# A change to a kernel

A Trainium2 kernel in Tile. Each change is traced through the code before it is run; then its result is given, and at the end why.

## The inputs

From the reference program:

~~~python
D_MODEL = 1024
BATCH = 1
SEQ = 2048
DEPTH = 1
HEAD_DIM = 64
MIX_WIDTH = D_MODEL
FOX_HEADS = (MIX_WIDTH // 2) // HEAD_DIM
SWA_Q_HEADS = (MIX_WIDTH // 2) // HEAD_DIM
SWA_KV_HEADS = 2
SWA_GROUP = SWA_Q_HEADS // SWA_KV_HEADS
WINDOW = 128
Q_BLOCK = 128
ROPE_THETA = 10000.0
RMS_EPS = 1e-6
FOX_W = FOX_HEADS * HEAD_DIM
SWA_W = SWA_Q_HEADS * HEAD_DIM
SWA_KV_W = SWA_KV_HEADS * HEAD_DIM
IN_SIZES = (FOX_W, FOX_W, FOX_W, FOX_HEADS, FOX_W, SWA_W, SWA_KV_W, SWA_KV_W, SWA_W)
IN_WIDTH = FOX_W * 4 + FOX_HEADS + SWA_W * 2 + SWA_KV_W * 2
kernel_name = "hybrid_fox_swa_sink_parallel_heads"
_drawn_inputs = setup_inputs
def setup_inputs(seed: int = 0) -> dict:
    key = jax.random.key(seed)
    ks = jax.random.split(key, 12)
    x = jax.random.normal(ks[0], (BATCH, SEQ, D_MODEL), jnp.float32)
    c = jax.random.normal(ks[1], (BATCH, D_MODEL), jnp.float32)
    positions = jnp.broadcast_to(jnp.arange(SEQ, dtype=jnp.int32)[None, :], (BATCH, SEQ))
    w_ada = jax.random.normal(ks[2], (DEPTH, D_MODEL, 3 * D_MODEL), jnp.float32) * (0.5 * D_MODEL ** -0.5)
    b_ada = jax.random.normal(ks[3], (DEPTH, 3 * D_MODEL), jnp.float32) * 0.02
    g_pre = 1.0 + 0.1 * jax.random.normal(ks[4], (DEPTH, D_MODEL), jnp.float32)
    w_in = jax.random.normal(ks[5], (DEPTH, D_MODEL, IN_WIDTH), jnp.float32) * D_MODEL ** -0.5
    b_fgate = jax.random.uniform(ks[6], (DEPTH, FOX_HEADS), jnp.float32, 1.0, 4.0)
    sinks = jax.random.normal(ks[7], (DEPTH, SWA_Q_HEADS), jnp.float32)
    w_out = jax.random.normal(ks[8], (DEPTH, MIX_WIDTH, D_MODEL), jnp.float32) * MIX_WIDTH ** -0.5
    g_post = 1.0 + 0.1 * jax.random.normal(ks[9], (DEPTH, D_MODEL), jnp.float32)
    return {"x": x, "c": c, "positions": positions, "w_ada": w_ada, "b_ada": b_ada,
            "g_pre": g_pre, "w_in": w_in, "b_fgate": b_fgate, "sinks": sinks,
            "w_out": w_out, "g_post": g_post}
def setup_inputs(seed=0):
    import zlib
    import numpy as np
    out = dict(_drawn_inputs(seed))
    spreads = {}
    factors = {'sinks': 8.0}
    for name, (base, spread) in spreads.items():
        noise = np.random.default_rng([zlib.crc32(name.encode()), seed]).standard_normal(out[name].shape)
        drawn = base * np.exp(spread * noise) if base else spread * noise
        out[name] = __import__('jax').numpy.asarray(drawn.astype(out[name].dtype))
    for name, factor in factors.items():
        out[name] = (out[name] * factor).astype(out[name].dtype)
    return out
~~~

## The kernel

This version passes the check below. Parts that the changes do not touch are left out, as marked.

~~~python
import math
from contextlib import ExitStack
import concourse.bass as bass
import concourse.tile as tile
from concourse import mybir
from concourse.bass_isa import ReduceOp
from concourse.masks import make_identity
from concourse._compat import with_exitstack
F32 = mybir.dt.float32
F16 = mybir.dt.float16
BF16 = mybir.dt.bfloat16
I32 = mybir.dt.int32
# ... lines 13 to 15 left out
P = 128
S = 2048
D = 1024
KT = D // P
NB = S // P
CH = 512
NCH = S // CH
HALF = 1024
EPS = 1e-6
PS_SCALE = 2.0 ** -25
NEG = -1.0e30
VB = P + 8
# ... lines 28 to 30 left out
XM, XR, VW = 66, 69, 129
# ... lines 32 to 52 left out
):
    nc = tc.nc
    V, A, G, PE, SP = nc.vector, nc.scalar, nc.gpsimd, nc.tensor, nc.sync
# ... lines 56 to 59 left out
    dram = ctx.enter_context(tc.tile_pool(name="dram", bufs=1, space=DRAM))
    bkx = ExitStack()
    ps_bk = bkx.enter_context(tc.tile_pool(name="ps_bk", bufs=1, space=PSUM, reuse_waits="tile"))
    psx = ExitStack()
    ps_x = psx.enter_context(tc.tile_pool(name="ps_x", bufs=5, space=PSUM, reuse_waits="tile"))
    const = ctx.enter_context(tc.tile_pool(name="const", bufs=1))
    small = ctx.enter_context(tc.tile_pool(name="small", bufs=4))
    o_d = [dram.tile([CH, D], F32, name="o_d0")] + [dram.tile([4, 2, P, D], F16, name=f"o_d{t}") for t in range(1, NCH)]
# ... lines 68 to 71 left out
    def pow2_floor(dst, src, bits_tag):
        t = sm(1, bits_tag)
        V.tensor_scalar(t[:], src, 1.0e-30, None, op0=ALU.max)
        V.tensor_scalar(dst.bitcast(I32), t[:].bitcast(I32), 0x7F800000, None, op0=ALU.bitwise_and)
    def rsqrt_mean(dst, ss, n):
        for _ in rsqrt_parts(dst, ss, n):
            pass
    def rsqrt_parts(dst, ss, n, more=None):
# ... lines 80 to 89 left out
        for it in range(3):
# ... lines 91 to 97 left out
            y2 = dst if it == 2 else sm(n, "rs_y")
            V.scalar_tensor_tensor(y2[:], t[:], 1.5, y[:], op0=ALU.add, op1=ALU.mult)
            y = y2
    def root_scale(dst, ss):
        h = small.tile([P, 1], I32, tag="rs_h", name="sc_h")
        V.tensor_scalar(h[:], ss.bitcast(I32), 1, None, op0=ALU.logical_shift_right)
        V.tensor_scalar(dst.bitcast(I32), h[:], -1, 0x5F3759DF + (15 << 23), op0=ALU.mult, op1=ALU.add)
    right = ExitStack()
    hpx = ExitStack()
    hlate = ctx.enter_context(tc.tile_pool(name="hlate", bufs=1))
    hpool = hpx.enter_context(tc.tile_pool(name="hpool", bufs=1))
    wpool = right.enter_context(tc.tile_pool(name="wpool", bufs=2, side="right"))
    wpq = right.enter_context(tc.tile_pool(name="wpq", bufs=1, side="right"))
    mxp = right.enter_context(tc.tile_pool(name="mxp", bufs=3, side="right"))
    early = ExitStack()
    def early_pool(name, bufs):
        return early.enter_context(tc.tile_pool(name=name, bufs=bufs, side="right", reuse_waits="tile"))
# ... lines 115 to 117 left out
    swc = swx.enter_context(tc.tile_pool(name="swc", bufs=1))
    hT = [(hpool if i < 2 else hlate).tile([P, 2, KT, CH], F16, name=f"hT{i}") for i in range(NCH)]
# ... lines 120 to 126 left out
    identh = const.tile([P, P], F16, name="identh")
# ... lines 128 to 149 left out
    bk = [ps_bk.tile([P, CH], F32, name=f"bk{n}") for n in range(3)]
    held, order_ = set(), [0, 1, 2]
    def bank(hold=False):
        n = next(n for n in order_ if n not in held)
        order_.remove(n)
        order_.append(n)
        if hold:
            held.add(n)
        return n
    def release(n):
        held.discard(n)
        order_.remove(n)
        order_.append(n)
# ... lines 163 to 170 left out
    wq = {}
    kaps_seen = []
    first = ("kb", "vb", "zb0")
    def w_load(key, pieces, eng=None):
        width = VB if key == "vb" else P
        raw = (vbw if key == "vb" else wpool).tile([P, KT, width], F32, tag="wraw", name=f"wr_{key}")
# ... lines 177 to 180 left out
        wq[key] = [raw]
    def w_max(key):
        mx = sm(1, "w_mx")
        V.tensor_reduce(mx[:], wq[key][0][:], axis=AX.XY, op=ALU.max, apply_absolute_value=True)
# ... lines 185 to 187 left out
        wq[key].append(md)
    def w_back(key):
        mxr = mxp.tile([P, P], F32, tag="mxr", name="mxr")
        G.dma_start(mxr[:], wq[key].pop().rearrange("p o -> (p o)").partition_broadcast(P))
        wq[key].append(mxr)
    def w_scale(key):
        floor = key[:2] == "qk"
        raw, mxr = wq[key]
        if key in first:
            mx2 = mxr
        else:
            mx2 = sm(1, "w_mx2")
            V.tensor_reduce(mx2[:], mxr[:], axis=AX.X, op=ALU.max)
        pw = sm(1, "w_pw")
        pow2_floor(pw[:], mx2[:], "w_p2")
        if floor:
            V.tensor_tensor(pw[:], pw[:], pfl[:], op=ALU.max)
        sw = sm(1, "w_sw")
        V.reciprocal(sw[:], pw[:])
        V.tensor_scalar(sw[:], sw[:], 2.0 ** 14, None, op0=ALU.mult)
        wq[key] = [raw, pw, sw]
    def w_high(key):
# ... lines 210 to 216 stand in the diff
        raw, pw, sw, whl = wq[key]
        ks = slice(KT * part // parts, KT * (part + 1) // parts)
        V.scalar_tensor_tensor(whl[:, 1, ks], raw[:, ks], sw[:], whl[:, 0, ks], op0=ALU.mult, op1=ALU.subtract)
        if part == parts - 1:
            wq[key] = whl
            pws[key] = pw
    def w_split(key):
        w_scale(key)
        w_high(key)
        w_low(key, 0, 1)
    def o_store(on, pool, ci, rows_, cols_, eng, lag):
        if ci == 0:
            eng.dma_start(o_d[0][rows_, cols_].rearrange("(u p) c -> p u c", p=P), on)
            return
        u0, u1 = rows_.start // P, rows_.stop // P
        oh = pool.tile([P, u1 - u0, 2, on.shape[-1]], F16, tag="oh", name="oh")
        def low():
            V.tensor_tensor(oh[:, :, 1], on, oh[:, :, 0], op=ALU.subtract)
            eng.dma_start(o_d[ci][u0:u1, :, :, cols_].rearrange("u n p c -> p (u n) c"),
# ... lines 236 to 241 stand in the diff
        return const.tile([P, 1], F32, name=name)
    def w_done(key):
        kind, j = key[:2], key[2:]
        pw = pws[key]
        if kind == "qk":
            kap = kappa(pw, key)
            scl[key] = col(f"scl_{key}")
            V.tensor_scalar(scl[key][:], kap[:], kap[:], 0.125, op0=ALU.mult, op1=ALU.mult)
            isc[key] = col(f"isc_{key}")
            V.reciprocal(isc[key][:], scl[key][:])
        elif kind == "qb":
            kap = kappa(pw, key)
            scl[key] = col(f"scl_{key}")
            V.tensor_scalar(scl[key][:], kap[:], kaps["kb"][:], 0.125, op0=ALU.mult, op1=ALU.mult)
        elif kind == "va":
            kaps[key] = kappa(pw, key)
        else:
            czs[key] = col(f"cz_{key}")
            V.tensor_scalar(czs[key][:], pw[:], pH[:], 2.0 ** -29, op0=ALU.mult, op1=ALU.mult)
            n = int(j) + (4 if kind == "zb" else 0)
            V.tensor_tensor(fac8[:, n:n + 1], kaps["vb" if kind == "zb" else f"va{j}"][:], czs[key][:], op=ALU.mult)
    def pieces(key):
        kind, j = key[:2], int(key[2:] or 0)
        if kind == "vb":
            return [(OFF_VB, P), (OFF_FA, 8)]
        if kind == "qk":
            return [(OFF_QA + j * 64, 64), (OFF_KA + j * 64, 64)]
        return [({"qb": OFF_QB, "kb": OFF_KB, "va": OFF_VA, "za": OFF_ZA, "zb": OFF_ZB}[kind] + j * P, P)]
    def proj_units(key, ci, evac):
        st_ = {}
        def unit(k):
            if k == 0:
                st_[0] = bank(True)
            whl, ps = wq[key], bk[st_[0]][:]
            for n, (a, b) in enumerate(((0, 0), (0, 1), (1, 0))):
                PE.matmul(ps, whl[:, a, k, :], hT[ci][:, b, k, :],
                          start=(k == 0 and n == 0), stop=(k == KT - 1 and n == 2))
# ... lines 279 to 306 stand in the diff
            def mul():
                V.scalar_tensor_tensor(t[:], t[:], 1.0, ps, op0=ALU.add, op1=ALU.mult)
                free()
                G.dma_start(z_d[kt, :, ci * CH:(ci + 1) * CH], t[:])
            after(1, lambda: A.activation(t[:], ps, AF.Tanh, scale=czs[key][:]))
            after(2, mul)
        return evac
    xt, rstd, xlate = {}, {}, {}
    def load_x(t):
        if t // 4 == 1:
            xt[t] = hT[3][:, (t % 4) // 2, 4 * (t % 2):4 * (t % 2) + 4, :].rearrange("p k n -> p (k n)").bitcast(F32)
        else:
            xt[t] = (xlate["pool"] if t >= 12 else xin).tile([P, D], F32, tag="xt", name=f"xt{t}")[:]
        SP.dma_start(xt[t], xs[t * P:(t + 1) * P, :])
    def squares(ci, us=range(4)):
        if ci not in rstd:
            rstd[ci] = sm(4, "ss"), sm(4, "rst")
        for u in us:
            junk = hst.tile([P, D], BF16, tag="junk", name="junk", bufs=1)
            A.activation(junk[:], xt[ci * 4 + u], AF.Square, accum_out=rstd[ci][0][:, u:u + 1])
    def root(ci):
        ss, rst = rstd[ci]
        rsqrt_mean(rst, ss[:], 4)
    def normal(ci, us=range(4)):
        for u in us:
# ... lines 332 to 336 left out
    def turn(ci, k):
        px = ps_x.tile([P, CH], F32, tag="x", name="px")
        for u in range(4):
            PE.transpose(px[:, u * P:(u + 1) * P], xt[ci * 4 + u][:, k * P:(k + 1) * P], ident[:])
        hf = hst.tile([P, CH], F32, tag="hf", name="hf")
        hi, lo = hT[ci][:, 0, k, :], hT[ci][:, 1, k, :]
        def scaled():
            for dst in ([hi] if k % 2 == 0 else []) + [hf[:]]:
                A.activation(dst, px[:], AF.Identity, scale=Gp[:, k:k + 1], bias=Shp[:, k:k + 1])
        def split():
            if k % 2:
                V.tensor_copy(hi, hf[:])
            V.tensor_tensor(lo, hf[:], hi, op=ALU.subtract)
# ... lines 350 to 354 left out
    def spread(g):
        gr, gc = slice(32 * g, 32 * g + 32), slice(g * CH, (g + 1) * CH)
        for r in range(4):
            rr = slice(32 * r, 32 * r + 32)
# ... lines 359 to 361 left out
    st = start.enter_context(tc.tile_pool(name="start", bufs=1, reuse_waits="tile"))
    wad = start.enter_context(tc.tile_pool(name="wad", bufs=8, reuse_waits="tile"))
    with tc.manual_schedule():
# ... lines 365 to 383 left out
        for key in first[:2]:
# ... lines 385 to 389 left out
        PE.transpose(bk[0][:, :P], rows[:], ident[:])
        cols = st.tile([P, 40], F32, name="cols")
        V.tensor_copy(cols[:], bk[0][:, :40])
# ... lines 393 to 399 left out
        pm = {1: [ps_x.tile([P, CH], F32, tag="x", name="pm") for _ in range(2)], 0: [bk[1], bk[2]]}
        acc = [st.tile([P, D], F32, name=f"acc{n}") for n in range(2)]
        def ada_mm(half, lhsT, rows_, begin, end):
            for n in range(2):
                PE.matmul(pm[half][n][:], lhsT, rows_[:, n * CH:(n + 1) * CH], start=begin, stop=end)
# ... lines 405 to 414 left out
        def ada_col(half, dst):
            for n in range(2):
# ... lines 417 to 419 left out
                V.tensor_reduce(dst[:, 4 * n:4 * n + 4], dg, axis=AX.X, op=ALU.add)
# ... lines 421 to 480 left out
        for n, key in enumerate(first[:2]):
            V.tensor_reduce(mx3[:, n:n + 1], wq[key][0][:], axis=AX.XY, op=ALU.max, apply_absolute_value=True)
        PE.transpose(bk[0][0:2, 0:P], mx3[:], ident[:])
# ... lines 484 to 487 left out
        V.tensor_reduce(m3[:], bk[0][0:2, 0:P], axis=AX.X, op=ALU.max)
        dg3 = st.tile([2, 2], F32, name="dg3")
        V.tensor_scalar(dg3[:], ident[0:2, 0:2], m3[:], None, op0=ALU.mult)
        PE.matmul(bk[0][:, P:P + 2], ones[0:2, :], dg3[:], start=True, stop=True)
# ... lines 492 to 496 left out
        V.tensor_copy(mxs[:, 0:2], bk[0][:, P:P + 2])
        for n, key in enumerate(first[:2]):
            wq[key].append(mxs[:, n:n + 1])
        w_scale("kb")
        w_scale("vb")
        w_high("kb")
        w_high("vb")
# ... lines 504 to 515 left out
        w_low("kb", 0, 1)
        w_low("vb", 0, 1)
# ... lines 518 to 529 left out
        PE.transpose(bk[0][0:1, 0:P], bmx[:], ident[:])
        bm = st.tile([1, 1], F32, name="bm")
        V.tensor_reduce(bm[:], bk[0][0:1, 0:P], axis=AX.X, op=ALU.max)
        PE.matmul(bk[0][:, P:P + 1], ones[0:1, :], bm[:], start=True, stop=True)
        pow2_floor(pH[:], bk[0][:, P:P + 1], "p2t")
# ... lines 535 to 539 left out
        root1 = rsqrt_parts(rstd[1][1], rstd[1][0][:], 4)
        for k in range(KT):
            turned[k][0]()
            turned[k][1]()
            if k >= 2:
                next(root1, None)
            if k + 5 < KT:
                turned.append(turn(0, k + 5))
        V.tensor_reduce(mxs[:, 2:3], wq["zb0"][0][:], axis=AX.XY, op=ALU.max, apply_absolute_value=True)
        for key in ("kb", "vb"):
            kaps[key] = kappa(pws[key], key)
        V.tensor_scalar(kf[:], kaps["vb"][:], PS_SCALE, None, op0=ALU.mult)
        normal(1, (0, 1))
        spread(0)
        for t in range(8, 12):
            load_x(t)
    start.close()
    fx, abp = {}, None
    def open_fox():
        nonlocal abp
        xlx.close()
        abp = swa_pool("abp", 4)
# ... lines 562 to 567 stand in the diff
        fx["crow"] = fxv.tile([P, P], F16, name="crow")
        for ap, val in ((vt[:, :, :, 64:65], 1.0), (cst[:], 0.0), (fx["lk"][:], 0.0), (fx["lq"][0][:], 0.0),
                        (fx["lq"][1][:], 0.0), (cst[:, 64:65], XA), (cst[:, 65:66], XB),
                        (cst[:, 66:67], XA), (cst[:, 67:68], XB), (cst[:, 68:69], XC)):
            V.memset(ap, val)
    def const_turn():
# ... lines 574 to 583 stand in the diff
    op_ = swa_pool("op", 3)
    onp = swa_pool("onp", 2)
    stp = swa_pool("stp", 2)
    kvp = swa_pool("kvp", 1)
    swt = swa_pool("swt", 1)
    fap = swa_pool("fap", 1)
    xlx = ExitStack()
    xlate["pool"] = xlx.enter_context(tc.tile_pool(name="xlate", bufs=4, reuse_waits="tile"))
    fl = fap.tile([P, NB, 8], F32, name="fl")
    kst = [kvp.tile([P, 2, S], F16, name=f"kst{g}") for g in range(2)]
    vb = kvp.tile([P, NB, 2, P], F16, name="vb")
    def evac_rope(ci, finish, pool):
        cols_ = slice(ci * CH, (ci + 1) * CH)
        def evac(ps, free):
            qf = swt.tile([P, CH], F32, tag="qf", name="qf")
            qs = swt.tile([P, CH], F32, tag="qs", name="qs")
            qc = op_.tile([P, CH], F32, tag="tz", name="qc")
            stg = (pool or abp).tile([P, 2, CH], F16, tag="st", name="stb")
            def copy():
                A.activation(qf[:], ps, AF.Copy, scale=PS_SCALE)
                for r in range(4):
                    SP.dma_start(qs[32 * r:32 * r + 32, :], qf[32 * (r ^ 1):32 * (r ^ 1) + 32, :])
            def cos():
                V.scalar_tensor_tensor(qc[:], ps, PS_SCALE, cosT[:, cols_], op0=ALU.mult, op1=ALU.mult)
# ... lines 608 to 620 left out
    def kb_units(ci):
        cols_ = slice(ci * CH, (ci + 1) * CH)
# ... lines 623 to 626 left out
        return proj_units("kb", ci, evac_rope(ci, finish, stp))
    def vb_units(ci):
        st_ = {}
        def unit(n_):
            u = n_ // 2
            if n_ % 4 == 0:
                st_[u // 2] = bank(True)
            whl, o = wq["vb"], (u % 2) * VB
            ps = bk[st_[u // 2]][:, o:o + VB]
            for k in range(4 * (n_ % 2), 4 * (n_ % 2) + 4):
                for n, (a, b) in enumerate(((0, 0), (1, 0), (0, 1))):
                    PE.matmul(ps, hT[ci][:, a, k, u * P:(u + 1) * P], whl[:, b, k, :],
                              start=(k == 0 and n == 0), stop=(k == KT - 1 and n == 2))
            if n_ % 4 == 3:
                t0, n = 4 * ci + 2 * (u // 2), st_[u // 2]
                ps2 = bk[n][:, 0:2 * VB].rearrange("p (t c) -> p t c", t=2)
                def high():
                    for h in range(2):
                        A.activation(vb[:, t0:t0 + 2, h, 0:64], ps2[:, :, 64 * h:64 * h + 64], AF.Copy, scale=PS_SCALE)
                def low():
                    for h in range(2):
                        V.scalar_tensor_tensor(vb[:, t0:t0 + 2, h, 64:128], ps2[:, :, 64 * h:64 * h + 64], PS_SCALE,
                                               vb[:, t0:t0 + 2, h, 0:64], op0=ALU.mult, op1=ALU.subtract)
                    V.scalar_tensor_tensor(fl[:, t0:t0 + 2, :], ps2[:, :, P:VB], kf[:],
                                           bfg[:].unsqueeze(1).broadcast_to([P, 2, 8]), op0=ALU.mult, op1=ALU.add)
                    release(n)
                after(1, high)
                after(2, low)
        return [lambda n=n: unit(n) for n in range(8)]
    def gates():
# ... lines 657 to 665 left out
        def sums():
            lsf = nf[:].rearrange("p t h -> p (t h)")
            held_ = bank(True)
            pc = bk[held_][:]
            PE.matmul(pc[:, 0:P], triu[:], lsf, start=True, stop=True)
            PE.matmul(pc[:, P:2 * P], ones[:], lsf, start=True, stop=True)
# ... lines 672 to 674 left out
            release(held_)
# ... lines 676 to 693 left out
        fx["sums"] = sums()
    ab = {}
    def qb_units(j, ci):
        def finish(stg):
            ab[j, ci] = stg
        return proj_units(f"qb{j}", ci, evac_rope(ci, finish, None))
    class Pair:
        def __init__(self, j, i):
            self.j, self.i, self.g = j, i, j // 2
            self.blocks = [(i + e, max(i + e - 1, 0), 1 + min(i + e, 1)) for e in range(2)]
            self.at = [0, 2 * self.blocks[0][2]]
            self.nt = 2 * sum(b[2] for b in self.blocks)
        def scores(self):
            self.pss = ps_s.tile([P, 2, CH], F32, tag="s", name="pss")
            q = ab[self.j, self.i // 4]
            for e, (i, k0, nk) in enumerate(self.blocks):
                qo, o = (i % 4) * P, e * 2 * P
                for n, (a, b) in enumerate(((0, 0), (0, 1), (1, 0))):
                    for h in range(2):
                        r = slice(64 * h, 64 * h + 64)
                        PE.matmul(self.pss[:, h, o:o + nk * P], q[r, a, qo:qo + P],
# ... lines 715 to 729 left out
        def exps(self):
            self.rs = sm(4, "b_rs")
            for e, (i, k0, nk) in enumerate(self.blocks):
                for h in range(2):
                    p, c = self.sm_[:, e, h, :nk * P + 1], slice(2 * e + h, 2 * e + h + 1)
                    A.activation(p, p, AF.Exp, bias=self.nb[:, c], accum_out=self.rs[:, c])
        def turn(self):
            nt = self.nt
            px = ps_t.tile([P, 8, P], F32, tag="t", name="pxb")
            for e, (i, k0, nk) in enumerate(self.blocks):
                for h in range(2):
                    for b in range(nk):
                        PE.transpose(px[:, self.at[e] + h * nk + b, :], self.sm_[:, e, h, b * P:(b + 1) * P], ident[:])
            self.ptt = ptp.tile([P, 2, 8, P], F16, tag="pt", name="ptb")
            hi, lo = self.ptt[:, 0, 0:nt, :], self.ptt[:, 1, 0:nt, :]
            def low():
                V.tensor_tensor(lo, px[:, 0:nt, :], hi, op=ALU.subtract)
                self.rinv = sm(4, "b_ri")
                V.reciprocal(self.rinv[:], self.rs[:])
            after(1, lambda: A.activation(hi, px[:, 0:nt, :], AF.Copy))
            after(2, low)
        def pv(self):
            j, i = self.j, self.i
            po = ps_pv.tile([P, 4, 64], F32, tag="pv", name="pob")
            for e, (i_, k0, nk) in enumerate(self.blocks):
                for h in range(2):
                    for b in range(nk):
                        for n, (pp_, vv) in enumerate(((0, 0), (0, 1), (1, 0))):
                            PE.matmul(po[:, 2 * e + h, :], self.ptt[:, pp_, self.at[e] + h * nk + b, :],
                                      vb[:, k0 + b, self.g, 64 * vv:64 * vv + 64],
                                      start=(b == 0 and n == 0), stop=(b == nk - 1 and n == 2))
            def out_():
                on = onp.tile([P, 2, P], F32, tag="on", name="on")
                V.tensor_tensor(on[:].rearrange("p e (h d) -> p (e h) d", h=2), po[:],
                                self.rinv[:].unsqueeze(2).broadcast_to([P, 4, 64]), op=ALU.mult)
                o_store(on[:], onp, i // 4, slice((i % 4) * P, (i % 4 + 2) * P), slice((4 + j) * P, (5 + j) * P), G, 1)
# ... lines 766 to 772 stand in the diff
                                           (9, lambda: w_high(key)), (7, lambda: w_low(key, 0)),
# ... lines 774 to 779 stand in the diff
                    if n >= 3:
                        events.setdefault((13, 13, 14, 15, 16)[n - 3], []).append(f)
                else:
                    events.setdefault(max(at - lead, n), []).append(f)
        if key not in pkeys:
            pkeys.append(key)
# ... lines 786 to 795 stand in the diff
        PE.transpose(bk[2][0:1, 0:P], mxs[:, 2:3], ident[:])
        V.tensor_reduce(mz[:], bk[2][0:1, 0:P], axis=AX.X, op=ALU.max)
    def z_all():
        PE.matmul(bk[2][:, P:P + 1], ones[0:1, :], mz[:], start=True, stop=True)
        V.tensor_copy(mxs[:, 2:3], bk[2][:, P:P + 1])
        wq["zb0"].append(mxs[:, 2:3])
    at_slice(10, z_row)
    at_slice(12, z_all)
    for u in (2, 3):
        at_slice(11 + u, lambda u=u: normal(1, (u,)))
    at_slice(1, lambda: [load_x(t) for t in range(12, 16)])
    for ci in range(NCH):
        n0 = len(punits)
        add("kb", kb_units(ci))
        add("vb", vb_units(ci))
        if ci < 3:
            add(*others[ci])
            mine, punits[n0:] = punits[n0:], []
            at_ = ([14, 16, 17, 18, 19, 20, 21, 22], [6, 8, 10, 12, 14, 16, 18, 20], [6, 7, 9, 10, 12, 13, 15, 16])[ci]
            for n, u in enumerate(mine):
                punits.append(u)
# ... lines 817 to 820 left out
                    at_slice(n0 + (3 if ci else 9) + u, lambda ci=ci, u=u: squares(ci + 2, (u,)))
                    at_slice(len(punits) - (0 if ci else 10) + u, lambda ci=ci, u=u: normal(ci + 2, (u,)))
                at_slice(len(punits) - 13, lambda ci=ci: root(ci + 2))
            at_slice(n0 + 12, lambda ci=ci: spread(ci + 1))
    n0 = len(punits)
    at_slice(n0, lambda: open_fox())
    at_slice(n0 + 8, gates)
    add("qb0", qb_units(0, 0))
    add(*others[3])
    add("qb0", qb_units(0, 1))
    add(*others[4])
    N_PRO = len(punits)
    for n in range(4):
        at_slice(N_PRO + 20 + 3 * n, lambda: next(fx["sums"], None))
    qbs = [(f"qb{c_ // 4}", qb_units(c_ // 4, c_ % 4)) for c_ in range(2, 16)]
    n_o = 5
    for n, (key, us) in enumerate(qbs):
        add(key, us)
        lim = 5 + 5 * (n + 1) // 4 if n + 1 < len(qbs) else len(others)
        for key2, us2 in others[n_o:lim]:
            add(key2, us2)
# ... lines 842 to 849 stand in the diff
            T = Ts[hd % 2]
            stg = stp.tile([P, 2, CH], F16, tag="st", name="stq")
            def lo():
                V.scalar_tensor_tensor(stg[:, 1, :], ps, PS_SCALE, stg[:, 0, :], op0=ALU.mult, op1=ALU.subtract)
                free()
                SP.dma_start(T[0:64, 0:2, cols_], stg[0:64, 0, :].unsqueeze(1).broadcast_to([64, 2, CH]))
                SP.dma_start(T[64:128, 3, cols_], stg[64:128, 0, :])
                SP.dma_start(T[0:64, 2:4, cols_], stg[64:128, :, :])
                SP.dma_start(T[64:128, 1, cols_], stg[0:64, 1, :])
            after(1, lambda: A.activation(stg[:, 0, :], ps, AF.Copy, scale=PS_SCALE))
            after(2, lo)
        return evac
    def qk_units(hd, ci):
        return proj_units(f"qk{hd}", ci, evac_qk(hd, ci))
    def za_units(hd, n):
        j, ci = hd // 2, 2 * (hd % 2) + n
        return proj_units(f"za{j}", ci, evac_z(j, f"za{j}", ci))
# ... lines 867 to 874 stand in the diff
            if part in (3, 5):
                add(f"za{(hd - 1) // 2}", za_units(hd - 1, (part - 3) // 2))
            else:
                add(f"qk{hd}", qk_units(hd, (0, 1, 2, 0, 3)[part]))
    add("qk7", qk_units(7, 0))
    add("za3", za_units(6, 0))
    add("qk7", qk_units(7, 1))
    add("qk7", qk_units(7, 2))
    add("za3", za_units(6, 1))
    N_OPEN = len(punits)
    add("qk7", qk_units(7, 3))
    N_LAST = len(punits)
    for n in range(2):
        add("za3", za_units(7, n))
    windows = [Pair(j, i) for j in range(4) for i in range(0, NB, 2)]
    pos = [0]
    def fill(n, each=None):
        for _ in range(n):
            for f in events.pop(pos[0], []):
                f()
            punits[pos[0]]()
# ... lines 896 to 965 left out
    def fox_pool(name, bufs, **kw):
        return fox.enter_context(tc.tile_pool(name=name, bufs=bufs, reuse_waits="tile", **kw))
# ... lines 968 to 970 left out
    bk += [ps_bx.tile([P, CH], F32, name=f"bk{n}") for n in (3, 4)]
    order_ += [3, 4]
    foxl, foxo = ExitStack(), ExitStack()
    op_ = foxl.enter_context(tc.tile_pool(name="opa", bufs=2, reuse_waits="tile"))
    stp = foxl.enter_context(tc.tile_pool(name="stpa", bufs=3, reuse_waits="tile"))
    fxq = fox_pool("fxq", 1, side="right")
    gat = fox_pool("gat", 1, side="right")
    fxr = fox_pool("fxr", 3, side="right")
    cmask = gat.tile([P, CH], BF16, name="cmask")
    fxs = ExitStack()
    fxp = fxs.enter_context(tc.tile_pool(name="fxp", bufs=3, side="right", reuse_waits="tile"))
    fxh = fxs.enter_context(tc.tile_pool(name="fxh", bufs=3, side="right", reuse_waits="tile"))
# ... lines 983 to 988 left out
    def gate_use(k):
        if k == 0:
            V.tensor_scalar(gacc[:], gw[k][:], sil[:, 0:1], None, op0=ALU.mult)
        elif k < KT:
            V.scalar_tensor_tensor(gacc[:], gw[k][:], sil[:, k:k + 1], gacc[:], op0=ALU.mult, op1=ALU.add)
        elif k == KT:
            for n in range(2):
                cc = slice(n * CH, (n + 1) * CH)
                pg = bk[bank()][:]
                PE.matmul(pg, ones[:], gacc[:, cc], start=True, stop=True)
# ... lines 999 to 1002 left out
    def const_rows(n, eng):
        for slot, r0, r1 in ((0, 64, 66), (2, 66, 68), (0, 68, 69)):
            eng.dma_start(Ts[n][r0:r1, slot, :].rearrange("p (u q) -> p u q", q=P),
                          fx["crow"][r0:r1, :].unsqueeze(1).broadcast_to([r1 - r0, NB, P]))
    def ext_rows(cols, w, places):
        px = bk[bank()][:]
        PE.matmul(px[0:LW, 0:P], cols, identh[:], start=True, stop=True)
        rw = fxr.tile([48, P], F16, tag="rw", name="rw")
        def put():
            A.activation(rw[0:w, :], px[0:w, 0:P], AF.Copy)
            for c0, n, dst in places:
                SP.dma_start(dst, rw[c0:c0 + n, :])
        after(1, put)
    vt, lk, lq = fx["vt"], fx["lk"], fx["lq"]
    Ts = [fxq.tile([P, 4, S], F16, name=f"T{n}") for n in range(2)]
# ... lines 1018 to 1032 left out
    def max_units(hd, ci):
        T = Ts[hd % 2]
        def seg(u, pc):
# ... lines 1036 to 1040 left out
            mx = bk[bank()][:]
            PE.matmul(mx[:, :w], T[0:XM, 0, i * P:(i + 1) * P], T[0:XM, 2, pc * CH:pc * CH + w],
# ... lines 1043 to 1064 left out
        us = [lambda u=u, pc=pc: seg(u, pc) for u in range(4) for pc in range(ci + 1)]
        us[-1] = lambda f=us[-1]: (f(), rows())
        return us, ext
    class Step:
        def __init__(self, hd, ci, blocks, first, last):
            self.hd, self.ci, self.first, self.last = hd, ci, first, last
            self.blocks, o = [], 0
            for b in blocks:
                u0 = max(0, b - 4 * ci)
                self.blocks.append((b, u0, o))
                o += CH - u0 * P
            self.w = o
        def scores(self):
            T, ci = Ts[self.hd % 2], self.ci
            self.st = ps_st.tile([P, 2 * CH], F32, tag="st", name="sta")
            for b, u0, o in self.blocks:
                w = CH - u0 * P
                kb_ = slice(b * P, (b + 1) * P)
                qc = slice(ci * CH + u0 * P, (ci + 1) * CH)
                diag = b >= 4 * ci
                PE.matmul(self.st[:, o:o + w], T[:, 3, kb_], T[:, 1, qc], start=True, stop=False)
                PE.matmul(self.st[:, o:o + w], T[0:XR, 2, kb_], T[0:XR, 0, qc], start=False, stop=not diag)
                if diag:
                    PE.matmul(self.st[:, o:o + P], identb[:], dmaskT[:], start=False, stop=True)
# ... lines 1089 to 1091 left out
        def high(self):
            self.ph = fxh.tile([P, 2, 2 * CH], F16, tag="ph", name="pha")
# ... lines 1094 to 1096 left out
        def pv(self):
# ... lines 1098 to 1101 left out
            for n, (b, u0, o) in enumerate(self.blocks):
                for u in range(u0, 4):
                    pq = slice(o + (u - u0) * P, o + (u - u0 + 1) * P)
                    PE.matmul(po[:, u, :], ph[:, 0, pq], vt[:, b, hd, 0:65],
                              start=(self.first and n == 0 and u == 0), stop=False)
                    PE.matmul(po[:, u, 0:64], ph[:, 0, pq], vt[:, b, hd, 65:VW], start=False, stop=False)
                    PE.matmul(po[:, u, :], ph[:, 1, pq], vt[:, b, hd, 0:65], start=False,
                              stop=(self.last and n == len(self.blocks) - 1))
            if self.last:
# ... lines 1111 to 1114 left out
                o_store(on[:], op_, self.ci, slice(0, CH), slice(hd * 64, (hd + 1) * 64), SP, 1 if hd == 7 else 2)
        po_ = {}
    steps = []
    for hd in range(8):
        for ci in range(NCH):
            bl = [[b, b + 1] for b in range(0, 4 * ci + 4, 2)]
            steps += [Step(hd, ci, b, n == 0, n == len(bl) - 1) for n, b in enumerate(bl)]
    NS = len(steps) // 8
    munits, ext = [], None
    for hd in range(8):
        for ci in range(NCH):
            us, ext2 = max_units(hd, ci)
            munits += us[:4] + ([ext] if ext else []) + us[4:]
            ext = ext2
    munits += [lambda: None, lambda: None, ext]
    M_HEAD, M_LEAD, PV_LAG = 44, 34, 2
    def w_slot(n):
        return oio["w"][:, n // KT, n % KT, :]
    def open_out():
        nonlocal op_, stp
        foxl.close()
# ... lines 1136 to 1142 stand in the diff
        V.reciprocal(fm[:], fm[:])
        V.tensor_tensor(ysc[:], wrt[:], fm[:], op=ALU.mult)
        V.tensor_scalar(wsc[:], fac8[:], ysc[:], None, op0=ALU.mult)
    w_raw, ozp = {}, None
    def w_out_load(m):
        k, cc = m % KT, slice((m // KT) * CH, (m // KT + 1) * CH)
        if m < KT:
            w_raw[m] = stp.tile([P, CH], F32, tag="st", name=f"wo{m}")
        else:
            w_raw[m] = hT[3][:, k // 4, 2 * (k % 4):2 * (k % 4) + 2, :].rearrange("p k n -> p (k n)").bitcast(F32)
        SP.dma_start(w_raw[m][:], w_out0[k * P:(k + 1) * P, cc])
    def xy(n):
        return hT[2][:, n // 2, 4 * (n % 2):4 * (n % 2) + 4, :].rearrange("p k n -> p (k n)").bitcast(F32)
    def w_out_split(m):
        k, cc = m % KT, slice((m // KT) * CH, (m // KT + 1) * CH)
        raw, hi = w_raw.pop(m), w_slot(k)[:, cc]
# ... lines 1159 to 1164 stand in the diff
        def load(self):
            t = self.t
            rows_ = slice(t * P, (t + 1) * P)
            n = t % 2 if t < 4 or t % 4 > 1 else 2 + t % 2
            T, n = Ts[n // 2], n % 2
            if T is Ts[0]:
                o, z = T[:, n, :], T[:, 2 + n, :]
            else:
                o, z = T[:, 2 * n, :], T[:, 2 * n + 1, :]
            if t < 4:
                self.o = o.bitcast(F32)
                SP.dma_start(self.o, o_d[0][rows_, :])
            else:
                self.oT = o.rearrange("p (l k n) -> p l k n", l=2, k=KT)
                for n in range(2):
                    SP.dma_start_transpose(self.oT[:, n], o_d[t // 4][t % 4, n])
            self.z = z.bitcast(F32).rearrange("p (k n) -> p k n", k=KT)
            SP.dma_start(self.z, z_d[:, :, rows_].rearrange("k p n -> p k n"))
        def turn(self, lag):
            if self.t < 4:
                px = [bk[bank()][:].rearrange("p (k n) -> p k n", k=4) for _ in range(2)]
                for k in range(KT):
                    PE.transpose(px[k // 4][:, k % 4, :], self.o[:, k * P:(k + 1) * P], ident[:])
            self.hl = wpool.tile([P, 2, KT, P], F16, tag=("whl", "wraw")[self.t % 2], name="oz")
            self.sc = sm(1, "w_pw")
            hi, lo = self.hl[:, 0], self.hl[:, 1]
# ... lines 1191 to 1197 left out
                of = ozp.tile([P, KT, P], F32, tag="of", name="of")
                V.tensor_tensor(of[:], self.oT[:, 0], self.oT[:, 1], op=ALU.add)
                V.tensor_tensor(self.z, of[:], self.z, op=ALU.mult)
            def squares_():
                junk = stp.tile([P, KT, P], BF16, tag="st", name="zj")
                A.activation(junk[:], self.z, AF.Square, accum_out=gs[:])
            def scale_():
                pg = bk[bank()][:, 0:1]
                PE.matmul(pg, ones[:], gs[:], start=True, stop=True)
# ... lines 1207 to 1213 left out
            after(lag + 1, lambda: A.activation(hi, self.z, AF.Copy, scale=self.sc[:]))
            after(lag + 2, lambda: V.scalar_tensor_tensor(lo, self.z, self.sc[:], hi, op0=ALU.mult, op1=ALU.subtract))
        def last(self, k):
            h, w = k // 4, CH // 2
            cc = slice(CH + h * w, CH + (h + 1) * w)
# ... lines 1219 to 1221 left out
            if k % 4 == 0:
                self.b = bank(True)
            b = self.b
            py = bk[b][:, 0:w]
            for k2 in range(2 * (k % 4), 2 * (k % 4) + 2):
                for m_, (i, j) in enumerate(((0, 0), (0, 1), (1, 0))):
                    PE.matmul(py, self.hl[:, i, k2, :], w_slot(8 * j + k2)[:, cc],
# ... lines 1229 to 1231 left out
            def evac():
                junk = stp.tile([P, 2, CH], BF16, tag="st", name="yj")
                V.scalar_tensor_tensor(self.y[:, cc], py, self.inv[:], gacc[:, cc], op0=ALU.mult, op1=ALU.mult)
                A.activation(junk[:, 0, 0:w], py, AF.Square, scale=self.inv[:], accum_out=self.ss[:, 1 + h:2 + h])
                release(b)
# ... lines 1237 to 1246 left out
        def product(self, n, k):
            if n == 1 and self.t == NB - 1:
                return self.last(k)
            cc = slice(n * CH, (n + 1) * CH)
            if k == 0:
                self.b = bank(True)
# ... lines 1253 to 1257 left out
            py, b = bk[self.b][:], self.b
            for m_, (i, j) in enumerate(((0, 0), (0, 1), (1, 0))):
                PE.matmul(py, self.hl[:, i, k, :], w_slot(8 * j + k)[:, cc],
# ... lines 1261 to 1263 left out
            def evac():
                if n == 0:
                    self.y = xy(2 + self.t % 2)
                junk = stp.tile([P, 2, CH], BF16, tag="st", name="yj")
                V.scalar_tensor_tensor(self.y[:, cc], py, self.inv[:], gacc[:, cc], op0=ALU.mult, op1=ALU.mult)
                A.activation(junk[:, 0, :], py, AF.Square, scale=self.inv[:], accum_out=self.ss[:, n:n + 1])
                release(b)
# ... lines 1271 to 1279 left out
        def store(self):
            y, rst = self.y, self.rst
            parts = 2 if self.t == NB - 1 else 1
            for n in range(parts):
                cc = slice(n * D // parts, (n + 1) * D // parts)
# ... lines 1285 to 1310 left out
    with tc.manual_schedule():
# ... lines 1312 to 1319 left out
        pw_ = bk[bank()][:, 0:1]
        PE.matmul(pw_, ones[:], wsum[:], start=True, stop=True)
# ... lines 1322 to 1414 left out
        ozp = ozx.enter_context(tc.tile_pool(name="ozp", bufs=2, side="right", reuse_waits="tile"))
# ... lines 1416 to 1419 left out
    foxo.close()
    fox.close()
    bkx.close()
    right.close()
_INS = ["x", "c", "positions", "w_ada", "b_ada", "g_pre", "w_in", "b_fgate", "sinks", "w_out", "g_post"]
_OUTS = [((1, S, D), "float32")]
def kernel(**inputs):
# ... lines 1427 to 1433 left out
    for name in _INS:
        a = _np.ascontiguousarray(inputs[name])
        arrays[f"in_{name}_dram"] = a
        args.append(nc.dram_tensor(f"in_{name}_dram", a.shape, _mybir.dt.from_np(a.dtype), kind="ExternalInput").ap())
    freq = _np.array([[10000.0 ** (-(j % 32) / 32.0)] for j in range(P)], _np.float32)
    arrays["in_freq_dram"] = freq
    args.append(nc.dram_tensor("in_freq_dram", freq.shape, _mybir.dt.from_np(freq.dtype), kind="ExternalInput").ap())
    for i, (shape, dtype) in enumerate(_OUTS):
        dt = _mybir.dt.from_np(_np.dtype(dtype))
        args.append(nc.dram_tensor(f"out_{i}_dram", shape, dt, kind="ExternalOutput").ap())
# ... lines 1444 to 1447 left out
~~~

## The check

Each version is built for the chip and then run in the instruction-level simulator with its race detector on. The run must end, and the outputs must be finite and agree with the reference within bounds. A version can fail by a data race, a semaphore race, a deadlock, NaN or inf, wrong values, a read of memory that it has not written, or a refusal by the build. The simulator fills memory that was never written with NaN and refuses most reads of bytes that still belong to an earlier tile. Tile gives a tile its slot at its first write; tiles of one tag take their slots in the order in which the code first writes them, while other ready work may be reordered; a deadlock over slots is found when the kernel is built.

## Change 1, to the kernel above

~~~diff
--- before.py
+++ after.py
@@ -210,7 +210,13 @@
         raw, pw, sw = wq[key]
         width = VB if key == "vb" else P
         pool = vbw if key == "vb" else wpq if key[0] in "qk" else wpool
-        whl = pool.tile([P, 2, KT, width], F16, tag="whl", name=f"wh_{key}")
+        if key[:2] == "va":
+            j = int(key[2:])
+            if j % 2 == 0:
+                wv[j // 2] = fx["wv"].tile([P, 2, KT, 2 * P], F16, tag="whl", name=f"wh_va{j}")
+            whl = wv[j // 2][:, :, :, (j % 2) * P:(j % 2 + 1) * P]
+        else:
+            whl = pool.tile([P, 2, KT, width], F16, tag="whl", name=f"wh_{key}")
         A.activation(whl[:, 0], raw[:], AF.Identity, scale=sw[:])
         wq[key].append(whl)
     def w_low(key, part, parts=2):
@@ -236,6 +242,7 @@
                           oh[:].rearrange("p u n c -> p (u n) c"))
         after(lag, lambda: A.activation(oh[:, :, 0], on, AF.Copy))
         after(lag + 1, low)
+    wv = {}
     pws = {}
     scl, isc, czs, kaps = {}, {}, {}, {}
     def col(name):
@@ -279,28 +286,29 @@
             if k == KT - 1:
                 evac(ps, lambda: release(st_[0]))
         return [lambda k=k: unit(k) for k in range(KT)]
-    def value_units(key, ci, dst):
+    def value_units(p, ci, vt):
         st_ = {}
         def unit(n_):
-            if n_ == 0:
-                st_[0] = bank(True)
-            whl, ps = wq[key], bk[st_[0]][:]
-            u = n_ // 2
-            for k in range(4 * (n_ % 2), 4 * (n_ % 2) + 4):
+            u, m = n_ // 4, n_ // 8
+            if n_ % 8 == 0:
+                st_[m] = bank(True)
+            ps = bk[st_[m]][:]
+            for k in range(2 * (n_ % 4), 2 * (n_ % 4) + 2):
                 for n, (a, b) in enumerate(((0, 0), (1, 0), (0, 1))):
-                    PE.matmul(ps[:, u * P:(u + 1) * P], hT[ci][:, a, k, u * P:(u + 1) * P], whl[:, b, k, :],
-                              start=(k == 0 and n == 0), stop=(k == KT - 1 and n == 2))
-            if n_ == 7:
-                hi, lo = dst()
-                pv4 = ps.rearrange("p (t h d) -> p t h d", t=4, h=2)
+                    PE.matmul(ps[:, (u % 2) * 2 * P:(u % 2 + 1) * 2 * P], hT[ci][:, a, k, u * P:(u + 1) * P],
+                              wv[p][:, b, k, :], start=(k == 0 and n == 0), stop=(k == KT - 1 and n == 2))
+            if n_ % 8 == 7:
+                t0, heads = 4 * ci + 2 * m, slice(4 * p, 4 * p + 4)
+                hi, lo = vt[:, t0:t0 + 2, heads, 0:64], vt[:, t0:t0 + 2, heads, 65:VW]
+                pv4 = ps.rearrange("p (t h d) -> p t h d", t=2, h=4)
                 after(1, lambda: A.activation(hi, pv4, AF.Copy, scale=PS_SCALE))
                 def low():
-                    for h in range(2):
-                        V.scalar_tensor_tensor(lo[:, :, h], pv4[:, :, h], PS_SCALE, hi[:, :, h],
+                    for t in range(2):
+                        V.scalar_tensor_tensor(lo[:, t], pv4[:, t], PS_SCALE, hi[:, t],
                                                op0=ALU.mult, op1=ALU.subtract)
-                    release(st_[0])
+                    release(st_[m])
                 after(2, low)
-        return [lambda n=n: unit(n) for n in range(8)]
+        return [lambda n=n: unit(n) for n in range(16)]
     def evac_z(kt, key, ci):
         def evac(ps, free):
             t = op_.tile([P, CH], F32, tag="tz", name="tz")
@@ -562,6 +570,7 @@
         early.close()
         fxv = right.enter_context(tc.tile_pool(name="fxv", bufs=1, side="right", reuse_waits="tile"))
         vt = fx["vt"] = fxv.tile([P, NB, 8, VW], F16, name="vt")
+        fx["wv"] = right.enter_context(tc.tile_pool(name="wv", bufs=1, side="right", reuse_waits="tile"))
         fx["lk"] = fxv.tile([P, LW], F16, name="lk")
         fx["lq"] = [fxv.tile([P, LW], F16, name=f"lq{n}") for n in range(2)]
         fx["cst"] = cst = fxv.tile([P, XR], F16, name="cst")
@@ -574,10 +583,14 @@
         px = bk[bank()][:]
         PE.matmul(px[0:XR, 0:P], fx["cst"][:], identh[:], start=True, stop=True)
         after(1, lambda: A.activation(fx["crow"][64:XR, :], px[64:XR, 0:P], AF.Copy))
-    def va_units(j, ci):
-        rows_ = slice(4 * ci, 4 * ci + 4)
-        heads = slice(2 * j, 2 * j + 2)
-        return value_units(f"va{j}", ci, lambda: (fx["vt"][:, rows_, heads, 0:64], fx["vt"][:, rows_, heads, 65:VW]))
+    def va_units(p, ci):
+        us = [lambda n=n: va_group(p, ci)[n]() for n in range(16)]
+        return us[:8], us[8:]
+    va_made = {}
+    def va_group(p, ci):
+        if (p, ci) not in va_made:
+            va_made[p, ci] = value_units(p, ci, fx["vt"])
+        return va_made[p, ci]
     swa = ExitStack()
     def swa_pool(name, bufs, **kw):
         return swa.enter_context(tc.tile_pool(name=name, bufs=bufs, reuse_waits="tile", **kw))
@@ -766,7 +779,10 @@
             after(1, out_)
     pkeys, punits = [], []
     def add(key, us):
-        if key not in pkeys and key not in ("kb", "vb"):
+        if key in ("va01", "va23"):
+            for j in key[2:]:
+                add(f"va{j}", [])
+        elif key not in pkeys and key not in ("kb", "vb"):
             at = len(punits) - {"za3": 4}.get(key, 20 if key[:2] == "za" else 0)
             for n, (lead, f) in enumerate(((42, lambda: w_load(key, pieces(key))), (31, lambda: w_max(key)),
                                            (21, lambda: w_back(key)), (12, lambda: w_scale(key)),
@@ -774,6 +790,8 @@
                                            (5, lambda: w_low(key, 1)), (4, lambda: w_done(key)))):
                 if n >= 4 and key[:2] in ("qk", "za"):
                     lead -= 1
+                if key in ("va0", "va2"):
+                    lead += 18
                 if n < 4 and key in ("qb0", "zb1"):
                     lead += (16, 14, 12, 4)[n]
                 if key == "zb0":
@@ -786,10 +804,12 @@
         punits.extend(us)
     events = {}
     others = []
-    for kind, j in (("zb", 0), ("zb", 1), ("va", 0), ("zb", 2), ("zb", 3), ("va", 1), ("va", 2)):
+    for kind, j in (("zb", 0), ("zb", 1), ("va", 0), ("zb", 2), ("zb", 3), ("va", 1)):
         key = f"{kind}{j}"
-        others += [(key, va_units(j, ci) if kind == "va" else proj_units(key, ci, evac_z(4 + j, key, ci)))
-                   for ci in range(NCH)]
+        if kind == "va":
+            others += [(("va01", "va23")[j], us) for ci in range(4 - 2 * j) for us in va_units(j, ci)]
+        else:
+            others += [(key, proj_units(key, ci, evac_z(4 + j, key, ci))) for ci in range(NCH)]
     def at_slice(n, f):
         events.setdefault(n, []).append(f)
     def z_row():
@@ -842,8 +862,8 @@
         n_o = lim
     N_SWA = len(punits)
     at_slice(N_SWA - 40, const_turn)
-    for ci in range(2):
-        add("va3", va_units(3, ci))
+    for us in va_units(1, 2):
+        add("va23", us)
     def evac_qk(hd, ci):
         cols_ = slice(ci * CH, (ci + 1) * CH)
         def evac(ps, free):
@@ -867,8 +887,8 @@
     for ci in range(NCH):
         add("qk0", qk_units(0, ci))
     N_QK0 = len(punits)
-    for ci in range(2, NCH):
-        add("va3", va_units(3, ci))
+    for us in va_units(1, 3):
+        add("va23", us)
     N_V3 = len(punits)
     for hd in range(1, 7):
         for part in range(6):
@@ -1136,7 +1156,7 @@
         hpx.close()
         wo = foxo.enter_context(tc.tile_pool(name="wo", bufs=1, reuse_waits="tile"))
         op_ = foxo.enter_context(tc.tile_pool(name="opo", bufs=2, reuse_waits="tile"))
-        stp = foxo.enter_context(tc.tile_pool(name="stpo", bufs=4, reuse_waits="tile"))
+        stp = Quarters(fx["wv"].tile([P, 2, KT, 2 * P], F16, tag="whl", name="sv"))
         oio["w"] = wo.tile([P, 2, KT, D], F16, name="wohl")
         fm = sm(1, "w_p2")
         V.tensor_reduce(fm[:], fac8[:], axis=AX.X, op=ALU.max)
@@ -1159,6 +1179,17 @@
         A.activation(hi, raw[:], AF.Copy, scale=wsc[:, k:k + 1])
         V.scalar_tensor_tensor(w_slot(8 + k)[:, cc], raw[:], wsc[:, k:k + 1], hi, op0=ALU.mult, op1=ALU.subtract)
     oio = {}
+    class Quarters:
+        def __init__(self, whole):
+            self.flat, self.n = whole[:].rearrange("p a k n -> p (a k n)"), 0
+        def tile(self, shape, dtype, **kw):
+            v = self.flat[:, self.n * HALF:(self.n + 1) * HALF]
+            self.n = (self.n + 1) % 4
+            if dtype == F32:
+                return v.bitcast(F32)
+            if dtype == BF16:
+                v = v.bitcast(BF16)
+            return v.rearrange("p (a b) -> p a b", a=shape[1])
     class Out:
         def __init__(self, t):
             self.t = t
~~~

### Trace

1. The diff, hunk by hunk.
- `w_high`: va keys write half-views of a `[P, 2, KT, 2 * P]` F16 tile (8 KiB per partition) from `fx["wv"]`, tag "whl", instead of wpool "whl".
- `wv = {}` is added.
- `value_units(p, ci, vt)`: 16 units over two banks, matmuls 256 columns wide.
- `open_fox`: opens pool `wv`, bufs=1, on the right side.
- `va_units` returns two lists of 8; `va_group` builds them lazily.
- `add`: keys "va01" and "va23" fan out to two va keys; `lead += 18` for va0 and va2.
- `others`: new order and contents.
- Two loops of `add("va3", ...)` become "va23".
- `open_out`: `stp` becomes `Quarters` over a third `wv` tile.
- `class Quarters` is added.

2. Names and views. `whl` is now a sliced view; `whl[:, 0]` and `whl[:, 1, ks]` index it as `[P, KT, P]` pieces. va1 reads `wv[0]`, made by `w_high("va0")`, whose event comes 18 slices earlier. "va01"[2:] yields "0" and "1", and the inner `add(f"va{j}", [])` is guarded by `pkeys`. `fx["vt"]` is read only when a unit runs, after `open_fox`. These close.

3. PSUM in `value_units`. Units 0 to 3 do u=0 in columns 0:256, 4 to 7 do u=1 in columns 256:512 of bank `st_[0]`; units 8 to 15 do u=2 and u=3 in `st_[1]`. Does the second group's `start` spoil the first? The Trainium skill's PSUM page says `first_mm` clears the bits of the whole 2 KiB bank, not the data. Group u=0 ends at k=7 before u=1 starts, so nothing accumulates onto a cleared bit. A half is 256 fp32, within a bank. `release(st_[m])` comes after `low`. The evacuation shapes agree: `pv4` is [P, 2, 4, 64] and `hi` is `vt[:, t0:t0+2, 4p:4p+4, 0:64]`. This closes.

4. Slice positions. Counting the printed units, each ci<3 block has 24, ci=3 has 16, then four lists of 8 give N_PRO = N = 120. Lines 817 to 820 are left out; units added there would shift everything from ci=3 on equally, so positions relative to N stand. `others` has zb0 at 0-3, zb1 at 4-7, va01 at 8-15, zb2 at 16-19, zb3 at 20-23, va23 at 24-27: 28 entries as before. In the qbs loop `lim` runs 6, 7, 8, 10, 11, 12, 13, 15, 16, 17, 18, 20, 21, 28. So qb1 (n=2) starts at N+32, and others[8], the first va01 list, at N+56.

5. Does the single `wv` slot turn over in time? others[15] occupies N+152 to N+159, the last readers of `wv[0]`. va23 starts at others[24], N+264; `w_high("va2")` fires at lead 9+18, N+237. That is later. `wv[1]` is last read in the `va_units(1, 3)` lists before N_V3, while `open_out` closes `hpx`, the pool of hT[0] and hT[1], which later qk and za units still read. So `sv` comes later. This closes.

6. Does the raw-weight pool keep up? `raw = (vbw if key == "vb" else wpool).tile(..., tag="wraw", ...)` with `wpool` bufs=2. A raw tile lives from `w_load` to the second `w_low`. Leads are 42 load, 31 max, 21 back, 12 scale, 9 high, 7 and 5 low.
- zb1 (at N-8): second low at N-13.
- qb1 (at N+32): load N-10, max N+1, scale N+20, high N+23, low N+25 and N+27.
- va0 (at N+56, plus 18): load N-4, max N+7, scale N+26, high N+29, low N+31 and N+33.
- va1 (at N+56): load N+14, max N+25, scale N+44, high N+47, low N+49 and N+51.

qb1 and va0 take the two slots, after qb0 and zb1 free theirs. At N+14 va1 becomes the third live "wraw" tile, yet the earliest release is qb1's at N+27.

7. Could the load merely wait? `w_max("va1")` at N+25 issues `V.tensor_reduce(mx[:], wq[key][0][:], ...)`, which needs that load. qb1's second low, `V.scalar_tensor_tensor(whl[:, 1, ks], raw[:, ks], ...)`, is issued on the same vector queue at N+27. `fill` pops events strictly by `pos[0]`. VectorE's queue is strict FIFO on the Trainium skill's TensorE page. So in the issued order: the reduce waits for the va1 DMA, the DMA waits for the slot, and the slot waits for an instruction behind the reduce. This is a closed cycle.

8. Is the model too strict, and does it reject the passing schedule? Old va0 loaded at N+14 when only qb1 was live, since zb1 ended at N-13. Old qb2 (at N+104) loaded at N+62, after qb1's N+27; old zb2 (others[12], N+112) at N+70, after va0's N+51. Old va3 (at N+296) loaded at N+254, after va1's second low at N+219. No old load overtakes a release in these. The fault is therefore new: va0's load moved from N+14 to N-4 and va1 took N+14.

9. Does the second pair suffer too? zb3 (at N+224) loads at N+182 and ends at N+219. va2 (at N+264) loads at N+204, after qb3's N+171. va3 loads at N+222, after N+219. qk0 (at N+312) loads at N+270, after va2's N+241. These fit; only the first pair collides, because qb1 sits 24 slices before va01.

10. Could reordering rescue it? A free scheduler might move qb1's low ahead of the reduce. The lines that drive the SWA slices (896 to 965) are left out, so whether they stand in `tc.manual_schedule()` is not visible. The explicit `after(lag, ...)` placement fits a fixed order, under which the cycle is certain.

11. `Quarters`. HALF=1024 F16 elements is 2 KiB: `[P, CH]` F32, `[P, 2, CH]` and `[P, KT, P]` BF16 all fit one quarter, and four quarters equal the former bufs=4. `wo{m}` returns a view, and `raw[:]` works on it. Reuse is ordered by ordinary dependencies on overlapping bytes. It closes.

12. Space. The `wv` pool adds 8 KiB in the SWA phase and `stpo` gives 8 KiB back at the end. The other pools are partly left out, so the total cannot be formed.

13. Weighing. PSUM groups, views, the `wv` slot and `Quarters` hold. The raw-weight ring does not: va1's load needs a third slot at N+14, and its reader at N+25 precedes the releasing read at N+27 on the same engine. The forecast is a slot deadlock at build, with the left-out scheduling context and the space total as the remaining doubt.

Verdict before the run: it deadlocks (chance of passing: 17 in 100).

### Result

The version deadlocked.

~~~text
DeadlockException: Deadlock detected!
Tile wr_va1_1953 (needed by I-1954, InstDMACopy from kernel.py::179) is waiting for a slot of tag 'wraw' of pool 'wpool' (bufs=2); all of that tag's slots are held by wr_qb1_1749, wr_va0_1824.
If the tiles on a line above must be live at the same time, raise bufs= for their tag or give some of them another tag.
  line 1475, in kernel: with _tile.TileContext(nc) as tc:
~~~

## Trying a fix

Steps 6 to 8 found it: `wr_va1_1953`, needed by the load I-1954, finds both "wraw" slots of `wpool` (bufs=2) held by `wr_qb1_1749` and `wr_va0_1824`. `lead += 18` made va0 overlap qb1. va1's load must follow qb1's second low at N+27.

~~~diff
--- before.py
+++ after.py
@@ -793,4 +793,6 @@
                 if key in ("va0", "va2"):
                     lead += 18
+                if n < 3 and key == "va1":
+                    lead -= (14, 11, 5)[n]
                 if n < 4 and key in ("qb0", "zb1"):
                     lead += (16, 14, 12, 4)[n]
~~~

va1 now loads at N+28, reduces at N+36 and reads back at N+40, before its unchanged scale at N+44. The load follows qb1's last raw read at N+27, so no reader stands ahead of the release. va1 ends at N+51, before qb2 loads at N+62; the later intervals keep at most two tiles. No space is added. What remains is a fault that the deadlock hid, in `Quarters` or in the left-out scheduling lines. Chance of passing: 83 in 100.

The patched version passed the check.

The run confirms that retiming va1's first three events suffices; it was not run on a chip. The patch cures the fault for the check and gives up fourteen slices of va1's load lead. Two wordings of the cause are wrong. "made va0 overlap qb1": with its lead of 42 va0 would load at N+14, still before N+27. "must follow": a release by va0 before N+14 would serve too.

## Why change 1 failed

The deciding rule comes from the message: a third tile of a two-slot tag waits until one of the holders is released. Likely the cycle closes as step 7 says, since the wait has a reader on VectorE ahead of the first releasing read in the order in which `fill` pops events. Before the change the spacing of the keys protected these lines: after qb1 only va0 loaded, at N+14, and qb2 not before N+62.

On a chip. The build stops while the instructions are being ordered, so no program exists and nothing reaches a chip.

The trace in hindsight. Step 6 decided it: "At N+14 va1 becomes the third live "wraw" tile, yet the earliest release is qb1's at N+27". Step 7 supplied the engine cycle behind it; the message does not name that reduce. Steps 8 and 9 hold as well. Step 10 rested on left-out lines for the scheduling context; the result settles that no reordering rescued the version. Step 12's space doubt is settled by the patched version, which keeps the same pools. Steps 3, 5 and 11 cleared the PSUM groups, the `wv` slot and `Quarters`, and the patched version passes with them.

To carry over. When a change moves a load's lead or shifts weight keys in a staged schedule, list each key's load slice and last-read slice for the shared tag, and, where all bufs are held at a load, check that neither the load nor anything that waits for it stands ahead, in an in-order queue, of an instruction that the needed release waits for.
